# A change to a kernel

A Trainium2 kernel in raw Bass. Each change is traced through the code before it is run; then its result is given, and at the end why.

## The inputs

From the reference program:

~~~python
D_MODEL = 1024
BATCH = 1
SEQ = 1024
DEPTH = 1
EPS = 1e-6
MEM_LEN = 256
SSM_WIDTH = D_MODEL // 2
SSM_GROUP = 16
SSM_GROUPS = SSM_WIDTH // SSM_GROUP
SSM_STATE = 64
SGU_WIDTH = D_MODEL // 2
SGU_HEADS = 4
SGU_HEAD_DIM = SGU_WIDTH // SGU_HEADS
CHUNK = 128
XA_HEADS = 4
XA_HEAD_DIM = 128
XA_WIDTH = XA_HEADS * XA_HEAD_DIM
N_BRANCHES = 3
BRANCH_WIDTH = 512
IN_COLS = SSM_WIDTH + 2 * SGU_WIDTH + XA_WIDTH
N_GROUPS = 8
EXPERTS_PER_GROUP = 8
N_EXPERTS = N_GROUPS * EXPERTS_PER_GROUP
TOP_K = 2
D_FF_EXPERT = D_MODEL // 2
MOE_BLOCK = 128
kernel_name = "hybrid_s5_gmlp_memxattn_hmoe"
~~~

The reference program's inputs, by name, type and shape:

~~~text
x: float32 [1, 1024, 1024]
mem: float32 [1, 256, 1024]
g_mix: float32 [1, 1024]
g_mem: float32 [1, 1024]
w_in: float32 [1, 1024, 2048]
w_gate: float32 [1, 1024, 3072]
b_gate: float32 [1, 3072]
lam_re: float32 [1, 32, 64]
lam_im: float32 [1, 32, 64]
log_dt: float32 [1, 32]
b_re: float32 [1, 32, 64, 16]
b_im: float32 [1, 32, 64, 16]
c_re: float32 [1, 32, 16, 64]
c_im: float32 [1, 32, 16, 64]
d_skip: float32 [1, 512]
w_glu: float32 [1, 512, 1024]
b_glu: float32 [1, 1024]
g_sgu: float32 [1, 512]
w_spatial: float32 [1, 4, 128, 128]
b_spatial: float32 [1, 4, 128]
w_kv: float32 [1, 1024, 1024]
w_branch: float32 [1, 3, 512, 1024]
w_out: float32 [1, 1024, 1024]
g_ffn: float32 [1, 1024]
w_group: float32 [1, 1024, 8]
b_group: float32 [1, 8]
w_router: float32 [1, 1024, 64]
b_router: float32 [1, 64]
w1: float32 [1, 64, 1024, 512]
w3: float32 [1, 64, 1024, 512]
w2: float32 [1, 64, 512, 1024]
g_final: float32 [1024]
~~~

## The kernel

This version passes the check below. Parts that the changes do not touch are left out, as marked.

~~~python
from contextlib import ExitStack
import math
import concourse.bass as bass
from concourse import mybir
F32 = mybir.dt.float32
I32 = mybir.dt.int32
U32 = mybir.dt.uint32
ALU = mybir.AluOpType
ACT = mybir.ActivationFunctionType
AX = mybir.AxisListType
P = 128
D = 1024
KD = D // P
T = 1024
NT = T // P
HALF = 512
MEM = 256
NM = MEM // P
W = 512
KW = W // P
HEADS = 4
G = 32
GH = 16
NP_ = 64
PAIRS = G // 2
STEP = 8
CH = T // STEP
QUADS = 4
QP = PAIRS // QUADS
NG, PER = 8, 8
E = NG * PER
FF = 512
CAP = 64
SLOTS = 3
TURNS = -(-E // SLOTS)
UNITS = E + 2 * T // CAP
SLOT_UNITS = TURNS + 2 * T // CAP
ROUTES = E + NG
EPS = 1e-6
N_SSM, N_BIAS = 18, 6
UP_INC = 16 * 16
ANG, SIN, COS = 14, 30, 32
ROUND = 1.5 * 2 ** 23
TURN_MID = 0.0019350051879882812
TURN_LOW = 2 * math.pi - 6.28125 - TURN_MID
QK_SCALE = 128 ** -0.5
def bc(ap, axis, n):
    x = ap.unsqueeze(axis)
    shape = list(x.shape)
    shape[axis] = n
    return x.broadcast_to(shape)
class Steps:
    def __init__(self, eng, sem):
        self.eng, self.sem, self.base, self.n = eng, sem, 0, 0
    def __call__(self, ins):
        ins.then_inc(self.sem, 1)
        self.n += 1
        self.eng.wait_ge(self.sem, self.base + self.n)
    def enter(self, i, per):
        self.kept = self.base + self.n
        self.base, self.n = self.kept + i * per, 0
    def leave(self, turns, per):
        assert self.n == per, (self.n, per)
        self.base, self.n = self.kept + turns * per, 0
def program(nc, x, mem, g_mix, g_mem, w_in, w_gate, b_gate, lam_re, lam_im, log_dt, b_re, b_im,
# ... lines 66 to 68 left out
    with ctx:
        def sb(name, shape, dt=F32):
            return ctx.enter_context(nc.sbuf_tensor(name, shape, dt))
        def sem(name):
            return ctx.enter_context(nc.semaphore(name))
        act_bank = [ctx.enter_context(nc.psum_tensor(f"act_bank{i}", [P, 512], F32)) for i in range(4)]
        dve_bank = [ctx.enter_context(nc.psum_tensor(f"dve_bank{i}", [P, 512], F32)) for i in range(4)]
        norm_store = sb("norm_store", [P, KD * T])
        mid_store = sb("mid_store", [P, 8192])
        unit = {n: sb(f"unit{n}", [P, 4096]) for n in range(4, 11)}
        rows_in = [sb(f"rows_in{s}", [P, D]) for s in range(2)]
        rows_norm = [sb(f"rows_norm{s}", [P, D]) for s in range(2)]
        gain_a = sb("gain_a", [P, D])
# ... lines 82 to 92 left out
        meansq = sb("meansq", [P, 8])
        root = sb("root", [P, 8])
        var = sb("var", [P, 8])
        rstd = sb("rstd", [P, 8])
        consts = sb("consts", [P, 2])
# ... lines 98 to 102 left out
        spans = sb("spans", [1, 3, SLOTS * TURNS], I32)
        unit_tokens = sb("unit_tokens", [CAP, UNITS], I32)
        gather_idx = [sb(f"gather_idx{s}", [CAP, 1], I32) for s in range(SLOTS)]
        nT = norm_store[:, :].rearrange("p (k t) -> p k t", k=KD)
        nT_phase = norm_store[:, :].rearrange("p (k c s) -> p k s c", k=KD, s=STEP)
        h_rows = norm_store[:, :].rearrange("p (i d) -> p i d", i=NT)
        XC = mid_store[:, 0:4096].rearrange("c (g n) -> c g n", g=G)
        XC_phase = mid_store[:, 0:4096].rearrange("c (g s h) -> c s g h", g=G, s=STEP)
        YC_phase = mid_store[:, 4096:8192].rearrange("c (s w) -> c s w", s=STEP)
        YC = mid_store[:, 4096:8192].rearrange("c (s g j h) -> c g j s h", s=STEP, j=PAIRS, g=2)
        CO = [unit[n][:, 0:PAIRS * 9 * GH].rearrange("p (j t h) -> p j t h", j=PAIRS, t=9) for n in (4, 9)]
        bc_store = unit[4][:, 2304:2304 + 6 * 256].rearrange("p (n j h) -> p n j h", n=6, j=PAIRS)
        B_in = [bc_store[:, n] for n in (0, 1)]
# ... lines 116 to 127 left out
        KT = unit[10][0:GH, :].rearrange("h (g t) -> h g t", g=G)
        prep_tmp = unit[10][:, :]
        UT = [unit[10][:, 1024 * s:1024 * (s + 1)].rearrange("p (g c) -> p g c", g=2 * QP) for s in range(2)]
# ... lines 131 to 135 left out
        def tiles(n, k):
            return unit[n][:, :].rearrange("p (k n) -> p k n", k=k)
# ... lines 138 to 163 left out
        before = unit[10][:, 2560:2560 + (NT + 1) * E].rearrange("p (i e) -> p i e", i=NT + 1)
# ... lines 165 to 167 left out
        small = unit[10][:, 3456:3456 + 640]
        exp_out = unit[9][:, 3264:3336]
        cap_steps = small[:, 464:479]
        exp_in = small[:, 546:618]
        spatial_raw = mid_store[:, 0:512].rearrange("t (h s) -> t h s", h=HEADS)
        prep_phase_tmp = unit[10][:, 2048:4096]
        square_dump = rows_norm[0][:, 0:HALF]
        cmp_store = unit[9][:, 0:2048]
        def up(ap):
            return ap.rearrange("p (k h w n) -> p k h w n", k=4, h=2, w=2)
        w13 = [[up(unit[5][:, :]), up(unit[6][:, :])],
               [up(mid_store[:, 0:4096]), up(mid_store[:, 4096:8192])],
               [up(unit[8][:, :]), up(unit[9][:, :])]]
# ... lines 181 to 190 left out
        xf_dram = nc.dram_tensor("xf_rows", [T, D], F32, kind="Internal").ap()
        table_dram = nc.dram_tensor("unit_token_table", [CAP * UNITS, 1], I32, kind="Internal").ap()
        table_rows = table_dram.rearrange("(p n) a -> p (n a)", p=CAP)
        y_dram = nc.dram_tensor("unit_results", [UNITS * CAP, D], F32, kind="Internal").ap()
        act_filled, act_drained = sem("act_filled"), sem("act_drained")
        dve_filled, dve_drained = sem("dve_filled"), sem("dve_drained")
        act_step, dve_step, pool_step = sem("act_step"), sem("dve_step"), sem("pool_step")
        consts_made, masks_made = sem("consts_made"), sem("masks_made")
        x_loaded = [sem(f"x_loaded{s}") for s in range(2)]
        root_made = [sem(f"root_made{s}") for s in range(2)]
        row_normed = [sem(f"row_normed{s}") for s in range(2)]
        row_turned = [sem(f"row_turned{s}") for s in range(2)]
        gains_loaded, ssm_loaded, bias_loaded = sem("gains_loaded"), sem("ssm_loaded"), sem("bias_loaded")
        gain_loaded = {n: sem(f"gain_{n}_loaded") for n in ("mem", "ffn", "final", "spatial")}
        spatial_loaded, spatial_masked = sem("spatial_loaded"), sem("spatial_masked")
        idx_copied = [sem(f"idx_copied{s}") for s in range(SLOTS)]
# ... lines 207 to 222 left out
        per_slot = {n: [sem(f"{n}{s}") for s in range(SLOTS)] for n in
                    ("tok_gathered", "tok_turned", "xT_ready", "gu_ready", "silu_ready", "hid_ready",
                     "hid_turned", "hidT_ready", "y_ready", "y_drained", "y_stored")}
# ... lines 226 to 228 left out
        act_jobs, dve_jobs = {}, {}
        def plan(jobs, name, n):
            jobs[name] = sum(c for _, c in jobs.values()), n
# ... lines 232 to 241 left out
        def job(jobs, name, i=0):
            return jobs[name][0] + i
        def jobs_end(jobs, name):
            return jobs[name][0] + jobs[name][1]
        def out_job(i):
            return job(dve_jobs, "out", 3 * i - 1 if i else 0)
        def logits_job(i):
            return job(dve_jobs, "out", 3 * i + 4 if i < NT - 1 else 3 * i + 2)
        last_of = [max(e for e in range(E) if e % SLOTS == s) for s in range(SLOTS)]
        def each_unit(eng, body, numbered=False):
            def one(e, s, t):
                at = bass.ds(e, 1)
                first = eng.value_load(spans[0:1, 0, at], min_val=0, max_val=SLOT_UNITS)
                end = eng.value_load(spans[0:1, 1, at], min_val=0, max_val=SLOT_UNITS)
                if numbered:
                    shift = eng.value_load(spans[0:1, 2, at], min_val=0, max_val=UNITS)
                with eng.Fori(first, end) as c:
                    if numbered:
                        t = nc.s_assert_within(c + shift, 0, UNITS - 1, skip_runtime_bounds_check_because=(
                            "the units of all experts are at most UNITS"))
                    body(c, s, t)
            with eng.Fori(0, E // SLOTS) as t:
                for s in range(SLOTS):
                    one(t * SLOTS + s, s, t)
            for e in range(E // SLOTS * SLOTS, E):
                one(e, e % SLOTS, e // SLOTS)
        block = ctx.enter_context(nc.Block())
        @block.sync
        def _(sp):
            x_tiles = x[0].rearrange("(i p) d -> i p d", p=P)
            with sp.Fori(0, NT // 2) as t:
                for s in range(2):
                    sp.wait_ge(row_normed[s], t)
                    sp.dma_start(rows_in[s][:, :], x_tiles[bass.ds(2 * t + s, 1)].rearrange("i p d -> (i p) d")
                                 ).then_inc(x_loaded[s], 16)
            def columns(w, a, n):
                return w[:, a:a + n].rearrange("(k p) n -> p k n", p=P)
            sp.dma_start(w_ssm, columns(w_in[0], 0, W)).then_inc(w_loaded["ssm"], 16)
            sp.wait_ge(dve_drained, jobs_end(dve_jobs, "kernel"))
            sp.wait_ge(results_cleared, 16 * 4)
            for s in range(STEP):
# ... lines 283 to 292 left out
            for i in range(NM):
                sp.wait_ge(row_normed[i], NT // 2)
                sp.dma_start(rows_in[i][:, :], mem_tiles[i]).then_inc(x_loaded[i], 16)
            sp.wait_ge(dve_filled, jobs_end(dve_jobs, "glu_a"))
            sp.dma_start(w_v, columns(w_in[0], 2 * W, W)).then_inc(w_loaded["v"], 16)
# ... lines 298 to 301 left out
            def gate_weights(m, s):
                for i in range(3):
                    sp.dma_start(w_gate_s[s][:, :, i], m(gate_cols)[i]).then_inc(gate_loaded[s], 16)
            def branch_weights(m, s):
                for i in range(3):
                    sp.dma_start(w_br_s[s][:, i], m(branch_cols)[i]).then_inc(gate_loaded[s], 16)
# ... lines 308 to 319 left out
                    def tile_m(a):
                        return a[bass.ds(2 * t + s, 1)].rearrange("m i p k c -> (m i) p k c")
# ... lines 322 to 327 left out
            def expert_up(w_up, s):
                for z in range(2):
                    for n in range(2):
                        src = w_up[n].rearrange("e (z k p) (h n) -> (e z) p k h n", z=2, p=P, h=2)[z]
                        for k in range(4):
                            sp.dma_start(w13[s][z][:, k, :, n, :], src[:, k]).then_inc(up_loaded[s], 16)
            def expert_down(w_down, s):
                sp.dma_start(w2s[s], w_down.rearrange("e (k p) n -> p (e k) n", p=P)).then_inc(down_loaded[s], 16)
            def expert(at):
                return (w1[0][at], w3[0][at]), w2[0][at]
# ... lines 338 to 349 left out
            for i in range(2, NT):
                sp.wait_ge(dve_drained, out_job(i - 2) + 2)
                sp.dma_start(rows_in[i % 2][:, :], x_tiles[i]).then_inc(x_loaded[i % 2], 16)
            sp.wait_ge(dve_filled, out_job(NT - 1) + 2)
            up, down = expert(bass.ds(1, 1))
# ... lines 355 to 360 left out
            def refill(e, s):
                first = sp.value_load(spans[0:1, 0, bass.ds(e, 1)], min_val=0, max_val=SLOT_UNITS)
                up, down = expert(bass.ds(e, 1))
                sp.wait_ge(per_slot["gu_ready"][s], first)
                expert_up(up, s)
                sp.wait_ge(per_slot["y_ready"][s], first)
                expert_down(down, s)
            with sp.Fori(1, E // SLOTS) as t:
# ... lines 369 to 379 left out
        def _(pool):
            step = Steps(pool, pool_step)
            step(nc.gpsimd.memset(ident[:, :], 0.0))
            nc.gpsimd.affine_select(out=ident[:, :], in_=ident[:, :], compare_op=ALU.not_equal, fill=1.0, base=0,
                                    pattern=[[-1, P]], channel_multiplier=1).then_inc(consts_made, 1)
            nc.gpsimd.memset(consts[:, 0:1], EPS).then_inc(consts_made, 1)
            nc.gpsimd.memset(consts[:, 1:2], math.pi / 2).then_inc(consts_made, 1)
            nc.gpsimd.memset(unit[6][:, :], 0.0).then_inc(toep_cleared, 1)
            pool.wait_ge(toep_cleared, 1)
            pool.wait_ge(x_loaded[0], 16 * NT // 2)
            for z in range(2):
                rows = (E + z * (UNITS - E) // 2) * CAP
                for n in range(2):
                    a = rows + n * 4 * P
                    pool.dma_start(y_dram[a:a + 4 * P].rearrange("(p b) d -> p (b d)", p=P), unit[6][:, :]
                                   ).then_inc(results_cleared, 16)
# ... lines 396 to 399 left out
            for s in range(STEP):
                pool.wait_ge(act_drained, job(act_jobs, "ssm_proj", s) + 1)
                nc.gpsimd.tensor_tensor(YC_phase[:, s].rearrange("c (g h) -> c g h", g=G), XC_phase[:, s],
                                        lane_row[:, :].rearrange("c (g h) -> c g h", g=G), ALU.mult).then_inc(skip_made, 1)
            for s in range(2):
                pool.wait_ge(row_normed[s], NT // 2)
            pool.dma_start(gain_a[:, :], bc(g_ffn[0], 0, P)).then_inc(gain_loaded["ffn"], 16)
            pool.wait_ge(skip_made, STEP)
            pool.dma_start(lane_row[:, :], bc(b_spatial[0].rearrange("h t -> (h t)"), 0, P)
# ... lines 409 to 411 left out
            for s in range(2):
                pool.wait_ge(row_normed[s], NT // 2 + 1)
            pool.dma_start(gain_b[:, :], bc(g_final, 0, P)).then_inc(gain_loaded["final"], 16)
            pool.wait_ge(act_filled, jobs_end(act_jobs, "vm"))
# ... lines 416 to 420 left out
            with pool.Fori(0, KD // 2) as t:
                for s in range(2):
                    pool.wait_ge(act_drained, t * 12 + (job(act_jobs, "gates", 6 * s + 6) - 12))
                    nc.gpsimd.tensor_copy(gate_bias_now[:, s], gate_bias[:, :, bass.ds(2 * t + s, 1)].rearrange(
                        "p i m -> p (i m)")).then_inc(gate_bias_picked, 1)
# ... lines 426 to 441 left out
            pool.wait_ge(table_filled, 16 * 2 * NT)
            pool.dma_start(unit_tokens[:, :], table_rows).then_inc(tokens_loaded, 16)
            for s in range(2):
                pool.wait_ge(xf_stored[s], 16 * NT // 2)
            pool.wait_ge(act_filled, jobs_end(act_jobs, "xfT"))
            def gather(c, s, u):
                pool.wait_ge(per_slot["tok_turned"][s], c)
                pool.wait_ge(tokens_loaded, 16)
                nc.gpsimd.tensor_copy(gather_idx[s][:, :], unit_tokens[:, bass.ds(u, 1)]
                                      ).then_inc(idx_copied[s], 1)
                pool.wait_ge(idx_copied[s], c + 1)
                pool.nop(nofuse=True)
                pool.indirect_dma_start(xg[s][0:CAP, :], None, xf_dram,
                                        bass.IndirectOffsetOnAxis(ap=gather_idx[s][:, 0:1], axis=0)
                                        ).then_inc(per_slot["tok_gathered"][s], 16)
            each_unit(pool, gather, numbered=True)
            ends = [pool.value_load(spans[0:1, 1, e:e + 1], min_val=0, max_val=SLOT_UNITS) for e in last_of]
            for s in range(SLOTS):
                pool.wait_ge(per_slot["y_stored"][s], ends[s] * 32)
            pool.nop(nofuse=True)
            for i in range(NT):
                s = i % 2
                if i >= 2:
                    pool.wait_ge(pick_used, i - 1)
                for c in range(2):
# ... lines 467 to 470 left out
        def _(pe):
            def act_bank_for(n):
                if n >= 4:
                    pe.wait_ge(act_drained, n - 3)
                return act_bank[n % 4]
            def dve_bank_for(n):
                if n >= 4:
                    pe.wait_ge(dve_drained, n - 3)
                return dve_bank[n % 4]
            def accumulate(out_, pairs, first=True):
                for n, (stationary, moving) in enumerate(pairs):
                    ins = nc.tensor.matmul(out_, stationary, moving, start=first and n == 0,
                                           stop=n == len(pairs) - 1)
                return ins
            def turn(bank, blocks, rows=P):
                for n, block_ in enumerate(blocks):
                    ins = nc.tensor.transpose(bank[:, n * rows:(n + 1) * rows], block_, ident[0:rows, 0:rows])
                return ins
            pe.wait_ge(consts_made, 3)
            with pe.Fori(0, NT // 2) as t:
                for s in range(2):
                    pe.wait_ge(row_normed[s], t + 1)
                    pe.wait_ge(act_drained, t * 2)
                    pe.wait_ge(dve_drained, t * 2)
                    turn(act_bank[s], [rows_norm[s][:, k * P:(k + 1) * P] for k in range(4)]
                         ).then_inc(act_filled, 1)
                    turn(dve_bank[s], [rows_norm[s][:, k * P:(k + 1) * P] for k in range(4, 8)]
                         ).then_inc(dve_filled, 1)
            pe.wait_ge(act_drained, NT)
            pe.wait_ge(dve_drained, NT)
            pe.wait_ge(w_loaded["ssm"], 16)
            for s in range(STEP):
                bank = act_bank_for(job(act_jobs, "ssm_proj", s))
                ins = accumulate(bank[:, :], [(nT_phase[:, k, s], w_ssm[:, k]) for k in range(KD)])
                ins.then_inc(act_filled, 1)
            pe.wait_ge(ssm_loaded, 16 * N_SSM)
            bank = dve_bank_for(job(dve_jobs, "c"))
            turn(bank, [c_raw[:, n] for n in range(4)]).then_inc(dve_filled, 1)
            pe.wait_ge(tables_made, 1)
            for q in range(QUADS):
# ... lines 511 to 519 left out
            for n in range(8):
                bank = act_bank_for(job(act_jobs, "bin", n))
                turn(bank, [Lmat[r][:, 2 * n + j].rearrange("p t h -> p (t h)") for j in range(2) for r in range(2)]
                     ).then_inc(act_filled, 1)
            pe.wait_ge(act_drained, jobs_end(act_jobs, "bin"))
            for q in range(QUADS):
                for n in range(2):
                    bank = act_bank_for(job(act_jobs, "chunk_in", 2 * q + n))
                    turn(bank, [XC[:, PAIRS * n + QP * q + j] for j in range(QP)]).then_inc(act_filled, 1)
                pe.wait_ge(act_drained, job(act_jobs, "chunk_in", 2 * q + 1) + 1)
                for r in range(2):
                    bank = dve_bank_for(job(dve_jobs, "chunks", 4 * q + r))
# ... lines 532 to 597 left out
            def scores(i):
                for n in range(2):
                    bank = act_bank_for(job(act_jobs, "scores", 2 * i + n))
                    for h in range(2):
                        ins = nc.tensor.matmul(bank[:, h * MEM:(h + 1) * MEM], qT[:, 2 * n + h, i * P:(i + 1) * P],
                                               kT[:, 2 * n + h], start=True, stop=True)
                    ins.then_inc(act_filled, 1)
# ... lines 605 to 644 left out
            with pe.Fori(0, KD // 2) as t:
                for s in range(2):
                    pe.wait_ge(gate_loaded[s], (t + 1) * 96)
                    for z in range(2):
                        cols = slice(z * HALF, (z + 1) * HALF)
                        for i in range(3):
                            n = 6 * s + 3 * z + i
                            g = job(act_jobs, "gates", n)
                            pe.wait_ge(act_drained, t * 12 + (g - 3))
                            ins = accumulate(act_bank[g % 4][:, :], [(w_gate_s[s][:, k, i], nT[:, k, cols]) for k in range(KD)])
                            ins.then_inc(act_filled, 1)
# ... lines 656 to 663 left out
            def project(i):
                for z in range(2):
                    bank = dve_bank_for(out_job(i) + z)
                    ins = accumulate(bank[:, :], [(mergedT[:, k, i * P:(i + 1) * P],
                                                   w_out_s[k // 4][:, k % 4, z * HALF:(z + 1) * HALF]) for k in range(KD)])
                    ins.then_inc(dve_filled, 1)
            project(0)
            for i in range(NT):
# ... lines 672 to 674 left out
                for n in range(2):
                    bank = act_bank_for(job(act_jobs, "xfT", 2 * i + n))
                    ins = turn(bank, [rows_norm[i % 2][:, k * P:(k + 1) * P] for k in range(4 * n, 4 * n + 4)])
                    ins.then_inc(act_filled, 1)
                pe.wait_ge(act_drained, job(act_jobs, "xfT", 2 * i + 2))
                bank = dve_bank_for(logits_job(i))
                ins = accumulate(bank[:, 0:ROUTES], [(xfT[i % 2][:, k], w_route[:, k]) for k in range(KD)])
# ... lines 682 to 684 left out
            for n, stationary in enumerate((lower, ones)):
                bank = dve_bank_for(job(dve_jobs, "rank", n))
                nc.tensor.matmul(bank[:, :], stationary, both.rearrange("p i e -> p (i e)"), start=True, stop=True
                                 ).then_inc(dve_filled, 1)
            pe.wait_ge(dve_drained, jobs_end(dve_jobs, "rank"))
            pe.wait_ge(routed, 1)
            def work(c, s, t):
                pe.wait_ge(per_slot["tok_gathered"][s], (c + 1) * 16)
                pe.nop(nofuse=True)
                turn_to = dve_bank[0]
                for k in range(KD):
                    ins = nc.tensor.transpose(turn_to[:, k * CAP:(k + 1) * CAP], xg[s][0:CAP, k * P:(k + 1) * P],
                                              ident[0:CAP, 0:CAP])
                ins.then_inc(per_slot["tok_turned"][s], 1)
                pe.wait_ge(per_slot["xT_ready"][s], c + 1)
                pe.wait_ge(up_loaded[s], (t + 1) * UP_INC)
                for k in range(KD):
                    for h in range(2):
                        ins = nc.tensor.matmul(act_bank[0][h * CAP:(h + 1) * CAP, :], xT[:, k],
                                               w13[s][k // 4][:, k % 4, h].rearrange("p w n -> p (w n)"),
                                               start=k == 0, stop=k == KD - 1)
                ins.then_inc(per_slot["gu_ready"][s], 1)
                pe.wait_ge(per_slot["hid_ready"][s], c + 1)
                turn(dve_bank[1], [hid[:, j * P:(j + 1) * P] for j in range(2)]
                     ).then_inc(per_slot["hid_turned"][s], 1)
                pe.wait_ge(per_slot["hidT_ready"][s], c + 1)
                pe.wait_ge(down_loaded[s], (t + 1) * 16)
                pe.wait_ge(per_slot["y_drained"][s], c)
                for n in range(4):
                    h, j = n // 2, n % 2
                    for z in range(2):
                        ins = nc.tensor.matmul(act_bank[1 + s][z * CAP:(z + 1) * CAP, :],
                                               hidT[:, j, h * CAP:(h + 1) * CAP],
                                               w2s[s][:, n, z * HALF:(z + 1) * HALF], start=n == 0, stop=n == 3)
                ins.then_inc(per_slot["y_ready"][s], 1)
            each_unit(pe, work)
        @block.scalar
        def _(act):
            step = Steps(act, act_step)
            act.dma_start(gain_a[:, :], bc(g_mix[0], 0, P)).then_inc(gains_loaded, 16)
            for n, v in enumerate((lam_re, lam_im)):
                for g2 in range(2):
# ... lines 727 to 750 left out
            act.wait_ge(consts_made, 3)
            def drained(ins):
                ins.then_inc(act_drained, 1)
            def mean_root(src, dump, s, width=D):
                step(nc.scalar.activation(dump, src, ACT.Square, scale=width ** -0.5,
                                          accum_out=meansq[:, s:s + 1]))
                nc.scalar.activation(root[:, s:s + 1], meansq[:, s:s + 1], ACT.Sqrt, bias=consts[:, 0:1]
                                     ).then_inc(root_made[s], 1)
            with act.Fori(0, NT // 2) as t:
                step.enter(t, 2)
                for s in range(2):
                    act.wait_ge(x_loaded[s], (t + 1) * 16)
                    act.wait_ge(dve_filled, t * 2)
                    mean_root(rows_in[s][:, :], rows_norm[s][:, :], s)
                for s in range(2):
                    act.wait_ge(act_filled, t * 2 + (s + 1))
                    drained(nc.scalar.activation(nT[:, 0:4, bass.ds((t * 2 + s) * P, P)],
                                                 act_bank[s][:, :].rearrange("p (k t) -> p k t", k=4), ACT.Copy))
                step.leave(NT // 2, 2)
            def drain(name, i, dst, func=ACT.Copy, width=512, shape=None, bias=None):
                n = job(act_jobs, name, i)
                act.wait_ge(act_filled, n + 1)
                src = act_bank[n % 4][:, 0:width]
                if shape:
                    src = src.rearrange(shape[0], **shape[1])
                kw = {"bias": bias} if bias is not None else {}
                ins = nc.scalar.activation(dst, src, func, **kw)
                drained(ins)
                return ins
            for s in range(STEP):
                drain("ssm_proj", s, XC_phase[:, s], shape=("c (g h) -> c g h", dict(g=G)))
            act.wait_ge(sin_args, 1)
            nc.scalar.activation(lam_v[:, SIN:SIN + 2], lam_v[:, ANG:ANG + 2], ACT.Sin, scale=0.5
                                 ).then_inc(sin_made, 1)
            nc.scalar.activation(lam_v[:, COS:COS + 2], lam_v[:, ANG:ANG + 2], ACT.Sin, scale=0.5,
                                 bias=consts[:, 1:2]).then_inc(sin_made, 1)
            for n in range(8):
                drain("bin", n, BinT[:, 2 * n:2 * n + 2], shape=("p (j r q) -> p j r q", dict(j=2, r=2)))
# ... lines 789 to 803 left out
                m = n // 2
                if n >= 2:
                    act.wait_ge(dve_drained, job(dve_jobs, "glu_a", n - 2) + 1)
                drain("glu_b", n, glu_gate[n % 2], ACT.Sigmoid, bias=glu_bias[:, KW + m:KW + m + 1])
            act.wait_ge(dve_drained, jobs_end(dve_jobs, "glu_a"))
            for i in range(NM):
                act.wait_ge(x_loaded[i], 16 * (NT // 2 + 1))
                mean_root(rows_in[i][:, :], rows_norm[i][:, :], i)
            for i in range(NM):
                drain("mem", i, memT[:, 0:4, i * P:(i + 1) * P], shape=("p (k m) -> p k m", dict(k=4)))
            for h in range(HEADS):
                drain("k", h, kT[:, h], width=MEM)
            for i in range(NM):
                drain("vm", i, vm[:, i])
            act.wait_ge(row_normed[0], NT // 2 + 1)
            for i in range(NT):
                b = i % 2
# ... lines 821 to 833 left out
            act.wait_ge(dve_filled, jobs_end(dve_jobs, "attend"))
            act.wait_ge(act_drained, jobs_end(act_jobs, "v"))
            for i in range(NT):
                ins = nc.scalar.activation(square_dump, v_rows[:, i], ACT.Square, scale=W ** -0.5,
                                           accum_out=meansq[:, i:i + 1])
                step(ins)
            nc.scalar.activation(root[:, :], meansq[:, :], ACT.Sqrt, bias=consts[:, 0:1]).then_inc(v_root, 1)
            for n in range(2 * KW):
                m, z = n // 2, n % 2
# ... lines 843 to 854 left out
            for i in range(NT):
# ... lines 856 to 861 left out
                act.wait_ge(xf_made, i + 1)
                act.dma_start(xf_dram[i * P:(i + 1) * P], rows_norm[s][:, :]).then_inc(xf_stored[s], 16)
                for n in range(2):
                    if i >= 2:
                        act.wait_ge(dve_filled, logits_job(i - 2) + 1)
                    drain("xfT", 2 * i + n, xfT[s][:, 4 * n:4 * n + 4], shape=("p (k t) -> p k t", dict(k=4)))
            act.wait_ge(group_max, 1)
            nc.scalar.activation(exp_out, exp_in, ACT.Exp).then_inc(group_sum, 1)
            act.wait_ge(routed, 1)
            def unit_work(c, s, u):
                act.wait_ge(per_slot["gu_ready"][s], c + 1)
                nc.scalar.activation(silu_g, act_bank[0][:, 0:256], ACT.Silu).then_inc(per_slot["silu_ready"][s], 1)
                act.wait_ge(per_slot["y_ready"][s], c + 1)
                act.wait_ge(per_slot["y_stored"][s], c * 32)
                nc.scalar.activation(y_rows[s], act_bank[1 + s][:, :], ACT.Copy).then_inc(per_slot["y_drained"][s], 1)
                act.wait_ge(per_slot["y_drained"][s], c + 1)
                for z in range(2):
                    act.dma_start(y_dram[bass.ds(u * CAP, CAP), z * HALF:(z + 1) * HALF],
                                  y_rows[s][z * CAP:(z + 1) * CAP]).then_inc(per_slot["y_stored"][s], 16)
            each_unit(act, unit_work, numbered=True)
            for i in range(NT):
                s = i % 2
# ... lines 884 to 891 left out
        def _(dve):
            v = nc.vector
            step = Steps(dve, dve_step)
            def inverse_root(a, b):
                at = slice(a, b)
                step(v.tensor_scalar(var[:, at], meansq[:, at], EPS, None, ALU.add))
                step(v.reciprocal(rstd[:, at], root[:, at]))
                step(v.tensor_tensor(var[:, at], var[:, at], rstd[:, at], ALU.mult))
                step(v.tensor_tensor(var[:, at], var[:, at], rstd[:, at], ALU.mult))
                step(v.tensor_scalar(var[:, at], var[:, at], -0.5, 1.5, ALU.mult, ALU.add))
                step(v.tensor_tensor(rstd[:, at], rstd[:, at], var[:, at], ALU.mult))
            def norm(dst, src, s, gain):
                return v.scalar_tensor_tensor(out=dst, in0=src, scalar=rstd[:, s:s + 1], in1=gain,
                                              op0=ALU.mult, op1=ALU.mult)
            dve.wait_ge(gains_loaded, 16)
            with dve.Fori(0, NT // 2) as t:
                step.enter(t, 12)
                for s in range(2):
                    dve.wait_ge(root_made[s], t + 1)
                    inverse_root(s, s + 1)
                    norm(rows_norm[s][:, :], rows_in[s][:, :], s, gain_a[:, :]).then_inc(row_normed[s], 1)
                for s in range(2):
                    dve.wait_ge(dve_filled, t * 2 + (s + 1))
                    v.tensor_copy(nT[:, 4:8, bass.ds((t * 2 + s) * P, P)],
                                  dve_bank[s][:, :].rearrange("p (k t) -> p k t", k=4)).then_inc(dve_drained, 1)
                step.leave(NT // 2, 12)
            def drain(name, i, emit):
                n = job(dve_jobs, name, i)
                dve.wait_ge(dve_filled, n + 1)
                return emit(dve_bank[n % 4]).then_inc(dve_drained, 1)
            def L(n, m=1):
                return lam_v[:, n] if m == 1 else lam_v[:, n:n + m]
            def tt(o, a, b, op):
                step(v.tensor_tensor(o, a, b, op))
            def ts(o, a, s1, op0, s2=None, op1=None):
                step(v.tensor_scalar(o, a, s1, s2, op0, op1) if op1 is not None else v.tensor_scalar(o, a, s1, None, op0))
            def mac(o, a, s, b, op0=ALU.mult, op1=ALU.add):
                step(v.scalar_tensor_tensor(out=o, in0=a, scalar=s, in1=b, op0=op0, op1=op1))
# ... lines 930 to 980 left out
            def complex_mul(o, a, b, tmp, conj_a=False):
                tt(tmp[0], a[0], b[0], ALU.mult)
                tt(tmp[1], a[1], b[1], ALU.mult)
                tt(tmp[2], a[0], b[1], ALU.mult)
                tt(tmp[3], a[1], b[0], ALU.mult)
                tt(o[0], tmp[0], tmp[1], ALU.add if conj_a else ALU.subtract)
                tt(o[1], tmp[2], tmp[3], ALU.subtract if conj_a else ALU.add)
            def lane_tmp(n, shape):
                size = math.prod(shape[1:])
                names = "abcd"[:len(shape) - 1]
                flat = prep_tmp[:, n * 1024:n * 1024 + size]
                return flat.rearrange(f"p ({' '.join(names)}) -> p {' '.join(names)}",
                                      **{k: s for k, s in zip(names, shape[1:])})
# ... lines 994 to 1092 left out
            for n in range(8):
                m, z = n // 2, n % 2
                k = job(dve_jobs, "glu_a", n)
                dve.wait_ge(act_drained, job(act_jobs, "glu_b", n) + 1)
                dve.wait_ge(dve_filled, k + 1)
                v.scalar_tensor_tensor(out=yT[0][:, m, z * HALF:(z + 1) * HALF], in0=dve_bank[k % 4][:, :],
                                       scalar=glu_bias[:, m:m + 1], in1=glu_gate[n % 2], op0=ALU.add, op1=ALU.mult
                                       ).then_inc(dve_drained, 1)
            dve.wait_ge(gain_loaded["mem"], 16)
            for i in range(NM):
                dve.wait_ge(root_made[i], NT // 2 + 1)
                inverse_root(i, i + 1)
                norm(rows_norm[i][:, :], rows_in[i][:, :], i, gain_b[:, :]).then_inc(row_normed[i], 1)
            for i in range(NM):
                drain("mem", i, lambda bank: v.tensor_copy(memT[:, 4:8, i * P:(i + 1) * P],
                                                           bank[:, :].rearrange("p (k m) -> p k m", k=4)))
            for n in range(2 * HEADS):
                drain("q", n, lambda bank: v.tensor_copy(qT[:, n // 2, (n % 2) * HALF:(n % 2 + 1) * HALF], bank[:, :]))
            def maxima(i):
                b = i % 2
                for n in range(2):
                    k = job(act_jobs, "scores", 2 * i + n)
                    dve.wait_ge(act_filled, k + 1)
                    step(v.tensor_reduce(soft[:, b, 2, 2 * n:2 * n + 2],
                                         act_bank[k % 4][:, :].rearrange("p (h m) -> p h m", h=2), AX.X, ALU.max))
                v.tensor_scalar(soft[:, b, 0], soft[:, b, 2], -QK_SCALE, None, ALU.mult).then_inc(max_made, 1)
                dve.wait_ge(max_made, i + 1)
            maxima(0)
            for i in range(NT):
                b = i % 2
                if i + 1 < NT:
                    maxima(i + 1)
                dve.wait_ge(act_drained, job(act_jobs, "scores", 2 * i + 2))
                step(v.reciprocal(soft[:, b, 2], soft[:, b, 1]))
                v.tensor_tensor(probs[b], probs[b], bc(soft[:, b, 2], 2, MEM), ALU.mult).then_inc(probs_made, 1)
# ... lines 1128 to 1137 left out
            dve.wait_ge(gain_loaded["spatial"], 16)
            dve.wait_ge(act_drained, jobs_end(act_jobs, "u"))
            for i in range(NT):
                k = job(dve_jobs, "mixing", i)
# ... lines 1142 to 1150 left out
            with dve.Fori(0, KD // 2) as t:
                step.enter(t, 4)
                for s in range(2):
                    for z in range(2):
                        for i in range(3):
                            n = 6 * s + 3 * z + i
                            g, b = job(act_jobs, "gates", n), job(dve_jobs, "branches", n)
                            dve.wait_ge(dve_filled, t * 12 + (b + 1))
                            dve.wait_ge(act_drained, t * 12 + (g + 1))
                            v.tensor_tensor(parts[i], dve_bank[b % 4][:, :], gates[n % 4], ALU.mult
                                            ).then_inc(dve_drained, 1)
# ... lines 1162 to 1164 left out
                            "p m t -> p (m t)"), parts[0], parts[2], ALU.add).then_inc(merged, 1)
                        dve.wait_ge(merged, t * 4 + (2 * s + z + 1))
                step.leave(KD // 2, 4)
            dve.wait_ge(gain_loaded["ffn"], 16)
            def residual(i):
                s = i % 2
                dve.wait_ge(x_loaded[s], 16 * (NT // 2 + 2 + i // 2))
                for z in range(2):
                    n = out_job(i) + z
                    dve.wait_ge(dve_filled, n + 1)
                    cols = slice(z * HALF, (z + 1) * HALF)
                    v.tensor_tensor(h_rows[:, i, cols], dve_bank[n % 4][:, :], rows_in[s][:, cols], ALU.add
                                    ).then_inc(dve_drained, 1)
            residual(0)
            for i in range(NT):
                s = i % 2
                dve.wait_ge(root_made[s], NT // 2 + 2 + i // 2)
                inverse_root(s, s + 1)
                norm(rows_norm[s][:, :], h_rows[:, i], s, gain_a[:, :]).then_inc(xf_made, 1)
                if i + 1 < NT:
                    residual(i + 1)
                n = logits_job(i)
                dve.wait_ge(dve_filled, n + 1)
# ... lines 1188 to 1191 left out
            def S(n, m=1):
                a = small[:, NT * n:NT * (n + m)]
                return a
            def first_index(dst, values, top, iota, tmp):
                n = values.shape[2]
                tt(tmp, values, bc(top, 2, n), ALU.is_lt)
                step(v.scalar_tensor_tensor(out=tmp, in0=tmp, scalar=1000.0, in1=bc(iota, 1, NT),
                                            op0=ALU.mult, op1=ALU.add))
                step(v.tensor_reduce(dst, tmp, AX.X, ALU.min))
# ... lines 1201 to 1266 left out
            step(v.tensor_reduce(gsum, exp_out[:, 0:64].rearrange("p (i g) -> p i g", i=NT), AX.X, ALU.add))
            mac(den, ratio, 1.0, gsum, ALU.add, ALU.mult)
            step(v.reciprocal(choice_w[:, 0], den))
            tt(choice_w[:, 1], choice_w[:, 0], ratio, ALU.mult)
            v.tensor_copy(route_mark[:, :], choice_w[:, 0, 0:1]).then_inc(routed, 1)
            def unit_work(c, s, t):
                dve.wait_ge(per_slot["tok_turned"][s], c + 1)
                v.tensor_copy(xT, dve_bank[0][:, :].rearrange("p (k t) -> p k t", k=KD)
                              ).then_inc(per_slot["xT_ready"][s], 1)
                dve.wait_ge(per_slot["silu_ready"][s], c + 1)
                v.tensor_tensor(hid, silu_g, act_bank[0][:, 256:512], ALU.mult).then_inc(per_slot["hid_ready"][s], 1)
                dve.wait_ge(per_slot["hid_turned"][s], c + 1)
                v.tensor_copy(hidT, dve_bank[1][:, 0:256].rearrange("p (j t) -> p j t", j=2)
                              ).then_inc(per_slot["hidT_ready"][s], 1)
            each_unit(dve, unit_work)
            dve.wait_ge(gain_loaded["final"], 16)
            for i in range(NT):
# ... lines 1284 to 1290 left out
                if i >= 2:
                    dve.wait_ge(out_stored[s], 16 * (i // 2))
                norm(mix_out[s], h_rows[:, i], s, gain_b[:, :]).then_inc(out_made, 1)
_INS = ["x", "mem", "g_mix", "g_mem", "w_in", "w_gate", "b_gate", "lam_re", "lam_im", "log_dt", "b_re", "b_im",
        "c_re", "c_im", "d_skip", "w_glu", "b_glu", "g_sgu", "w_spatial", "b_spatial", "w_kv", "w_branch",
        "w_out", "g_ffn", "w_group", "b_group", "w_router", "b_router", "w1", "w3", "w2", "g_final"]
def kernel(**inputs):
# ... lines 1298 to 1302 left out
    for name in _INS:
        a = np.ascontiguousarray(inputs[name])
        arrays[f"in_{name}"] = a
        args.append(nc.dram_tensor(f"in_{name}", a.shape, mybir.dt.from_np(a.dtype), kind="ExternalInput").ap())
    args.append(nc.dram_tensor("out_0", (1, T, D), F32, kind="ExternalOutput").ap())
# ... lines 1308 to 1310 left out
~~~

## The check

Each version is built for the chip and then run in the instruction-level simulator with its race detector on. The run must end, and the outputs must be finite and agree with the reference within bounds. A version can fail by a data race, a semaphore race, a deadlock, NaN or inf, wrong values, a read of memory that it has not written, or a refusal by the build. The simulator fills memory that was never written with NaN and refuses most reads of bytes that still belong to an earlier tile.

## Change 1, to the kernel above

~~~diff
--- before.py
+++ after.py
@@ -106,6 +106,7 @@
         nT = norm_store[:, :].rearrange("p (k t) -> p k t", k=KD)
         nT_phase = norm_store[:, :].rearrange("p (k c s) -> p k s c", k=KD, s=STEP)
         h_rows = norm_store[:, :].rearrange("p (i d) -> p i d", i=NT)
+        x_rows = mid_store[:, :].rearrange("p (i d) -> p i d", i=NT)
         XC = mid_store[:, 0:4096].rearrange("c (g n) -> c g n", g=G)
         XC_phase = mid_store[:, 0:4096].rearrange("c (g s h) -> c s g h", g=G, s=STEP)
         YC_phase = mid_store[:, 4096:8192].rearrange("c (s w) -> c s w", s=STEP)
@@ -171,6 +172,7 @@
         exp_in = small[:, 546:618]
         spatial_raw = mid_store[:, 0:512].rearrange("t (h s) -> t h s", h=HEADS)
         prep_phase_tmp = unit[10][:, 2048:4096]
+        square_x = [b[:, :] for b in rows_norm]
         square_dump = rows_norm[0][:, 0:HALF]
         cmp_store = unit[9][:, 0:2048]
         def up(ap):
@@ -197,6 +199,7 @@
         act_step, dve_step, pool_step = sem("act_step"), sem("dve_step"), sem("pool_step")
         consts_made, masks_made = sem("consts_made"), sem("masks_made")
         x_loaded = [sem(f"x_loaded{s}") for s in range(2)]
+        x_root, x_row_loaded = sem("x_root"), [sem(f"x_row{i}_loaded") for i in range(NT)]
         root_made = [sem(f"root_made{s}") for s in range(2)]
         row_normed = [sem(f"row_normed{s}") for s in range(2)]
         row_turned = [sem(f"row_turned{s}") for s in range(2)]
@@ -269,11 +272,8 @@
         @block.sync
         def _(sp):
             x_tiles = x[0].rearrange("(i p) d -> i p d", p=P)
-            with sp.Fori(0, NT // 2) as t:
-                for s in range(2):
-                    sp.wait_ge(row_normed[s], t)
-                    sp.dma_start(rows_in[s][:, :], x_tiles[bass.ds(2 * t + s, 1)].rearrange("i p d -> (i p) d")
-                                 ).then_inc(x_loaded[s], 16)
+            for i in range(NT):
+                sp.dma_start(x_rows[:, i], x_tiles[i]).then_inc(x_row_loaded[i], 16)
             def columns(w, a, n):
                 return w[:, a:a + n].rearrange("(k p) n -> p k n", p=P)
             sp.dma_start(w_ssm, columns(w_in[0], 0, W)).then_inc(w_loaded["ssm"], 16)
@@ -386,7 +386,7 @@
             nc.gpsimd.memset(consts[:, 1:2], math.pi / 2).then_inc(consts_made, 1)
             nc.gpsimd.memset(unit[6][:, :], 0.0).then_inc(toep_cleared, 1)
             pool.wait_ge(toep_cleared, 1)
-            pool.wait_ge(x_loaded[0], 16 * NT // 2)
+            pool.wait_ge(x_row_loaded[NT - 1], 16)
             for z in range(2):
                 rows = (E + z * (UNITS - E) // 2) * CAP
                 for n in range(2):
@@ -445,7 +445,7 @@
                 pool.wait_ge(xf_stored[s], 16 * NT // 2)
             pool.wait_ge(act_filled, jobs_end(act_jobs, "xfT"))
             def gather(c, s, u):
-                pool.wait_ge(per_slot["tok_turned"][s], c)
+                pool.wait_ge(per_slot["tok_turned"][s], c + 1)
                 pool.wait_ge(tokens_loaded, 16)
                 nc.gpsimd.tensor_copy(gather_idx[s][:, :], unit_tokens[:, bass.ds(u, 1)]
                                       ).then_inc(idx_copied[s], 1)
@@ -457,7 +457,7 @@
             each_unit(pool, gather, numbered=True)
             ends = [pool.value_load(spans[0:1, 1, e:e + 1], min_val=0, max_val=SLOT_UNITS) for e in last_of]
             for s in range(SLOTS):
-                pool.wait_ge(per_slot["y_stored"][s], ends[s] * 32)
+                pool.wait_ge(per_slot["y_stored"][s], ends[s] * 32 + 32)
             pool.nop(nofuse=True)
             for i in range(NT):
                 s = i % 2
@@ -487,15 +487,12 @@
                     ins = nc.tensor.transpose(bank[:, n * rows:(n + 1) * rows], block_, ident[0:rows, 0:rows])
                 return ins
             pe.wait_ge(consts_made, 3)
-            with pe.Fori(0, NT // 2) as t:
-                for s in range(2):
-                    pe.wait_ge(row_normed[s], t + 1)
-                    pe.wait_ge(act_drained, t * 2)
-                    pe.wait_ge(dve_drained, t * 2)
-                    turn(act_bank[s], [rows_norm[s][:, k * P:(k + 1) * P] for k in range(4)]
-                         ).then_inc(act_filled, 1)
-                    turn(dve_bank[s], [rows_norm[s][:, k * P:(k + 1) * P] for k in range(4, 8)]
-                         ).then_inc(dve_filled, 1)
+            for i in range(NT):
+                pe.wait_ge(row_normed[i % 2], i // 2 + 1)
+                bank = act_bank_for(job(act_jobs, "x", i))
+                turn(bank, [x_rows[:, i, k * P:(k + 1) * P] for k in range(4)]).then_inc(act_filled, 1)
+                bank = dve_bank_for(job(dve_jobs, "x", i))
+                turn(bank, [x_rows[:, i, k * P:(k + 1) * P] for k in range(4, 8)]).then_inc(dve_filled, 1)
             pe.wait_ge(act_drained, NT)
             pe.wait_ge(dve_drained, NT)
             pe.wait_ge(w_loaded["ssm"], 16)
@@ -688,6 +685,8 @@
                                  ).then_inc(dve_filled, 1)
             pe.wait_ge(dve_drained, jobs_end(dve_jobs, "rank"))
             pe.wait_ge(routed, 1)
+            for s in range(SLOTS):
+                pe.sem_inc(per_slot["tok_turned"][s], 1)
             def work(c, s, t):
                 pe.wait_ge(per_slot["tok_gathered"][s], (c + 1) * 16)
                 pe.nop(nofuse=True)
@@ -709,7 +708,7 @@
                      ).then_inc(per_slot["hid_turned"][s], 1)
                 pe.wait_ge(per_slot["hidT_ready"][s], c + 1)
                 pe.wait_ge(down_loaded[s], (t + 1) * 16)
-                pe.wait_ge(per_slot["y_drained"][s], c)
+                pe.wait_ge(per_slot["y_drained"][s], c + 1)
                 for n in range(4):
                     h, j = n // 2, n % 2
                     for z in range(2):
@@ -756,17 +755,6 @@
                                           accum_out=meansq[:, s:s + 1]))
                 nc.scalar.activation(root[:, s:s + 1], meansq[:, s:s + 1], ACT.Sqrt, bias=consts[:, 0:1]
                                      ).then_inc(root_made[s], 1)
-            with act.Fori(0, NT // 2) as t:
-                step.enter(t, 2)
-                for s in range(2):
-                    act.wait_ge(x_loaded[s], (t + 1) * 16)
-                    act.wait_ge(dve_filled, t * 2)
-                    mean_root(rows_in[s][:, :], rows_norm[s][:, :], s)
-                for s in range(2):
-                    act.wait_ge(act_filled, t * 2 + (s + 1))
-                    drained(nc.scalar.activation(nT[:, 0:4, bass.ds((t * 2 + s) * P, P)],
-                                                 act_bank[s][:, :].rearrange("p (k t) -> p k t", k=4), ACT.Copy))
-                step.leave(NT // 2, 2)
             def drain(name, i, dst, func=ACT.Copy, width=512, shape=None, bias=None):
                 n = job(act_jobs, name, i)
                 act.wait_ge(act_filled, n + 1)
@@ -777,6 +765,16 @@
                 ins = nc.scalar.activation(dst, src, func, **kw)
                 drained(ins)
                 return ins
+            for q in range(2):
+                tiles_ = range(4 * q, 4 * q + 4)
+                for i in tiles_:
+                    act.wait_ge(x_row_loaded[i], 16)
+                    step(nc.scalar.activation(square_x[i % 2], x_rows[:, i], ACT.Square, scale=D ** -0.5,
+                                              accum_out=meansq[:, i:i + 1]))
+                at = slice(4 * q, 4 * q + 4)
+                nc.scalar.activation(root[:, at], meansq[:, at], ACT.Sqrt, bias=consts[:, 0:1]).then_inc(x_root, 1)
+            for i in range(NT):
+                drain("x", i, nT[:, 0:4, i * P:(i + 1) * P], shape=("p (k t) -> p k t", dict(k=4)))
             for s in range(STEP):
                 drain("ssm_proj", s, XC_phase[:, s], shape=("c (g h) -> c g h", dict(g=G)))
             act.wait_ge(sin_args, 1)
@@ -807,7 +805,7 @@
                 drain("glu_b", n, glu_gate[n % 2], ACT.Sigmoid, bias=glu_bias[:, KW + m:KW + m + 1])
             act.wait_ge(dve_drained, jobs_end(dve_jobs, "glu_a"))
             for i in range(NM):
-                act.wait_ge(x_loaded[i], 16 * (NT // 2 + 1))
+                act.wait_ge(x_loaded[i], 16)
                 mean_root(rows_in[i][:, :], rows_norm[i][:, :], i)
             for i in range(NM):
                 drain("mem", i, memT[:, 0:4, i * P:(i + 1) * P], shape=("p (k m) -> p k m", dict(k=4)))
@@ -868,13 +866,16 @@
             act.wait_ge(group_max, 1)
             nc.scalar.activation(exp_out, exp_in, ACT.Exp).then_inc(group_sum, 1)
             act.wait_ge(routed, 1)
+            for s in range(SLOTS):
+                act.sem_inc(per_slot["y_drained"][s], 1)
+                act.sem_inc(per_slot["y_stored"][s], 32)
             def unit_work(c, s, u):
                 act.wait_ge(per_slot["gu_ready"][s], c + 1)
                 nc.scalar.activation(silu_g, act_bank[0][:, 0:256], ACT.Silu).then_inc(per_slot["silu_ready"][s], 1)
                 act.wait_ge(per_slot["y_ready"][s], c + 1)
-                act.wait_ge(per_slot["y_stored"][s], c * 32)
+                act.wait_ge(per_slot["y_stored"][s], c * 32 + 32)
                 nc.scalar.activation(y_rows[s], act_bank[1 + s][:, :], ACT.Copy).then_inc(per_slot["y_drained"][s], 1)
-                act.wait_ge(per_slot["y_drained"][s], c + 1)
+                act.wait_ge(per_slot["y_drained"][s], c + 2)
                 for z in range(2):
                     act.dma_start(y_dram[bass.ds(u * CAP, CAP), z * HALF:(z + 1) * HALF],
                                   y_rows[s][z * CAP:(z + 1) * CAP]).then_inc(per_slot["y_stored"][s], 16)
@@ -904,21 +905,18 @@
                 return v.scalar_tensor_tensor(out=dst, in0=src, scalar=rstd[:, s:s + 1], in1=gain,
                                               op0=ALU.mult, op1=ALU.mult)
             dve.wait_ge(gains_loaded, 16)
-            with dve.Fori(0, NT // 2) as t:
-                step.enter(t, 12)
-                for s in range(2):
-                    dve.wait_ge(root_made[s], t + 1)
-                    inverse_root(s, s + 1)
-                    norm(rows_norm[s][:, :], rows_in[s][:, :], s, gain_a[:, :]).then_inc(row_normed[s], 1)
-                for s in range(2):
-                    dve.wait_ge(dve_filled, t * 2 + (s + 1))
-                    v.tensor_copy(nT[:, 4:8, bass.ds((t * 2 + s) * P, P)],
-                                  dve_bank[s][:, :].rearrange("p (k t) -> p k t", k=4)).then_inc(dve_drained, 1)
-                step.leave(NT // 2, 12)
             def drain(name, i, emit):
                 n = job(dve_jobs, name, i)
                 dve.wait_ge(dve_filled, n + 1)
                 return emit(dve_bank[n % 4]).then_inc(dve_drained, 1)
+            for q in range(2):
+                dve.wait_ge(x_root, q + 1)
+                inverse_root(4 * q, 4 * q + 4)
+                for i in range(4 * q, 4 * q + 4):
+                    norm(x_rows[:, i], x_rows[:, i], i, gain_a[:, :]).then_inc(row_normed[i % 2], 1)
+            for i in range(NT):
+                drain("x", i, lambda bank: v.tensor_copy(nT[:, 4:8, i * P:(i + 1) * P],
+                                                         bank[:, :].rearrange("p (k t) -> p k t", k=4)))
             def L(n, m=1):
                 return lam_v[:, n] if m == 1 else lam_v[:, n:n + m]
             def tt(o, a, b, op):
@@ -1100,7 +1098,7 @@
                                        ).then_inc(dve_drained, 1)
             dve.wait_ge(gain_loaded["mem"], 16)
             for i in range(NM):
-                dve.wait_ge(root_made[i], NT // 2 + 1)
+                dve.wait_ge(root_made[i], 1)
                 inverse_root(i, i + 1)
                 norm(rows_norm[i][:, :], rows_in[i][:, :], i, gain_b[:, :]).then_inc(row_normed[i], 1)
             for i in range(NM):
@@ -1168,7 +1166,7 @@
             dve.wait_ge(gain_loaded["ffn"], 16)
             def residual(i):
                 s = i % 2
-                dve.wait_ge(x_loaded[s], 16 * (NT // 2 + 2 + i // 2))
+                dve.wait_ge(x_loaded[s], 16 * (2 + i // 2))
                 for z in range(2):
                     n = out_job(i) + z
                     dve.wait_ge(dve_filled, n + 1)
@@ -1178,7 +1176,7 @@
             residual(0)
             for i in range(NT):
                 s = i % 2
-                dve.wait_ge(root_made[s], NT // 2 + 2 + i // 2)
+                dve.wait_ge(root_made[s], 2 + i // 2)
                 inverse_root(s, s + 1)
                 norm(rows_norm[s][:, :], h_rows[:, i], s, gain_a[:, :]).then_inc(xf_made, 1)
                 if i + 1 < NT:
@@ -1270,7 +1268,7 @@
             tt(choice_w[:, 1], choice_w[:, 0], ratio, ALU.mult)
             v.tensor_copy(route_mark[:, :], choice_w[:, 0, 0:1]).then_inc(routed, 1)
             def unit_work(c, s, t):
-                dve.wait_ge(per_slot["tok_turned"][s], c + 1)
+                dve.wait_ge(per_slot["tok_turned"][s], c + 2)
                 v.tensor_copy(xT, dve_bank[0][:, :].rearrange("p (k t) -> p k t", k=KD)
                               ).then_inc(per_slot["xT_ready"][s], 1)
                 dve.wait_ge(per_slot["silu_ready"][s], c + 1)
~~~

### Trace

1. Hunks, in order.
- `x_rows`: a view of all of `mid_store`, 8 rows of 1024 fp32 per partition.
- `square_x`: the two `rows_norm` buffers as dumps.
- New semaphores `x_root` and eight `x_row_loaded`.
- SP: eight unconditional loads into `x_rows` replace the loop into `rows_in`.
- Pool: `x_row_loaded[NT - 1]` replaces the `x_loaded[0]` wait.
- Pool gather: `tok_turned` wait is now `c + 1`. The tail wait on `y_stored` grows by 32.
- PE: the x transposes are unrolled, read `x_rows` and rotate four banks per side.
- PE: primes `tok_turned` by 1. Its `y_drained` wait is now `c + 1`.
- ACT: the loop becomes squares, two batched roots and eight drains. `y_drained` is primed by 1 and `y_stored` by 32, with matching waits.
- DVE: the loop becomes two batched inverse roots, in-place norms and drains. Its `tok_turned` wait is now `c + 2`.
- Constants on `x_loaded` and `root_made` drop by 4 loop trips.

2. Loading and squaring. SP writes row i with `.then_inc(x_row_loaded[i], 16)`, and ACT waits 16 on that same row. Each semaphore has one DMA, so 16 means the full landing. The rows span 8*1024 = 8192 fp32, exactly the width of `mid_store`. ACT squares i=0 into `rows_norm[0]`, i=1 into `rows_norm[1]`, i=2 into `rows_norm[0]` again. `step` waits for completion of each, so the reused dump is ordered. `meansq[:, i:i + 1]` reaches column 7 of `[P, 8]`. The root of columns 0:4 follows four completed steps, and 4:8 follows the next four. The bias `consts[:, 0:1]` is covered by the retained `act.wait_ge(consts_made, 3)`.

3. Is the in-place norm safe against the square's read? DVE waits `x_root` 1, then 2. The Sqrt that increments it is issued after every square of the batch has completed, so DVE writes rows 0..3 only after ACT has read them. `inverse_root(0, 4)` and `(4, 8)` stay inside `var`, `rstd` and `root`, and each sub-step waits. `norm(x_rows[:, i], x_rows[:, i], i, ...)` takes `rstd` column i. Output and in0 coincide exactly. The Trainium skill's VectorE page warns of partial overlap in 2-port modes, which belong to single-source operations; here there are two tensor inputs and no shift. `gains_loaded` still precedes it.

4. PE handshakes. `row_normed[i % 2]` receives rows 0,2,4,6 or 1,3,5,7. Row 0 waits 1, row 3 waits 2, row 7 waits 4. Each side ends at 4 = NT//2, which later waits expect. The removed loop's waits protected `rows_norm` from overwrite during transpose and bank reuse. The first is unnecessary because PE now reads `x_rows`. For banks, with the "x" jobs first, row 4 takes bank 0 after drained count 1, and row 7 takes bank 3 after count 4. The drains wait filled counts 1 to 8. The plan entries for "x" are in left-out lines; the following `act_drained, NT` and the later job numbers already leave room for eight such jobs, but the printed lines do not show the key.

5. Could these streams deadlock? ACT issues all eight squares and both roots before its drains, depending only on DMA. DVE issues both norm batches before its drains, depending on ACT. PE may stop at row 4 until a drain, and both engines reach their drains without needing row 4. This closes.

6. Reuse of `mid_store`. ACT's `ssm_proj` drains write `XC_phase` over columns 0:4096. They wait for matmuls that PE issues after all x transposes and after `act_drained` and `dve_drained` reach NT. DVE's norms precede the transposes through `row_normed`. Pool's `YC_phase` write waits for the ssm drains, so columns 4096:8192 are equally ordered. `spatial_raw` and `w13[1]` load later in roles that depend on freed XC/YC, but their exact waits are partly left out. Early loads of SSM parameters on ACT's queue, and their buffers, are left out as well; the printed views put B in `unit[4]`.

7. Counters reduced. `rows_in` has no earlier user, and the memory loads make `x_loaded[i]` 16; ACT waits 16. `root_made[i]` becomes 1 and DVE waits 1. Residual row 0 waits 32, row 3 waits 48, row 7 waits 80: the memory load plus loads i//2+1. The old value for row 7 was 144, minus four removed trips of 16 gives 80. `root_made` for row 7 waits 5: one memory root plus four. The norm dumps for memory write `rows_norm` after all earlier ACT squares in step order.

8. Steps bookkeeping. ACT's old loop used 4*2 = 8 steps and the new one has 8. DVE's old loop used 4*12 = 48; the new one uses 2*6 = 12. `Steps` computes targets from its own counter, and later `enter` takes the current base, so no fixed target is stranded.

9. Token semaphore by hand. After priming, `tok_turned[s]` is 1. Gather c=0 waits 1; transposes make 2; DVE c=0 waits 2. Gather c=1 waits 2, meaning one turn done. For a middle c=5, the gather needs 6 and DVE needs 7. Can priming be mistaken for a turn? DVE's `c + 2` excludes it. `sem_inc` is a sequencer action and here proves no turn complete, but it stands only for an empty buffer. A cycle is also absent: PE primes after `routed`, which DVE gives before units begin, and Pool's printed gather is not needed for `routed`.

10. Result semaphores. `y_drained`: PE waits 1 at c=0, 2 at c=1; ACT's own completion wait is `c + 2`, so the store cannot begin on the priming alone. `y_stored`: primed 32, unit c=0 waits 32, two half stores raise it to 64, c=1 waits 64. The last total is `ends[s] * 32 + 32`; a slot with no unit meets 32 from priming.

11. Is `act.sem_inc(per_slot["y_stored"][s], 32)` legal on a semaphore DMAs use? The Trainium skill's DMA page advises a dedicated semaphore that is 0 at first DMA use. This departs from that. Arithmetically every increment and threshold is a multiple of 16, priming precedes the stores on the same ACT stream, and each wait needs the complete total. Whether a builder refuses the mixture is not shown, so it remains the main residual risk, together with the unseen semaphore total (nine are added).

12. Pool's start. The wait on `x_row_loaded[NT - 1]` merely delays the result clears, whose source has its own `toep_cleared` wait. SP's later wait on `results_cleared` needs nothing circular.

13. Weighing. No printed line yields a race, stall or wrong threshold. The riskiest new access is the in-place norm inside `mid_store`, closed by `x_root`, `row_normed` and the two NT drain waits before the XC writes. The primed DMA semaphore and unseen early tenants of `mid_store` leave doubt. The forecast is a pass.

Verdict before the run: it passes the check (chance of passing: 71 in 100).

### Result

The version passed the check.

## Why change 1 passed

A near version failed with a semaphore race:

~~~text
SemaphoreRace: Activation (I-3125) waits for semaphore $109 x_loaded0 >= 16, which can be met by SP (I-52) (incremented it to 16) and also by SP (I-58) (incremented it to 64): on hardware the wait may pass after either.
~~~

From that version to this one:

~~~diff
--- before.py
+++ after.py
@@ -200,5 +200,5 @@
         consts_made, masks_made = sem("consts_made"), sem("masks_made")
         x_loaded = [sem(f"x_loaded{s}") for s in range(2)]
-        x_root = sem("x_root")
+        x_root, x_row_loaded = sem("x_root"), [sem(f"x_row{i}_loaded") for i in range(NT)]
         root_made = [sem(f"root_made{s}") for s in range(2)]
         row_normed = [sem(f"row_normed{s}") for s in range(2)]
@@ -274,5 +274,5 @@
             x_tiles = x[0].rearrange("(i p) d -> i p d", p=P)
             for i in range(NT):
-                sp.dma_start(x_rows[:, i], x_tiles[i]).then_inc(x_loaded[i % 2], 16)
+                sp.dma_start(x_rows[:, i], x_tiles[i]).then_inc(x_row_loaded[i], 16)
             def columns(w, a, n):
                 return w[:, a:a + n].rearrange("(k p) n -> p k n", p=P)
@@ -387,5 +387,5 @@
             nc.gpsimd.memset(unit[6][:, :], 0.0).then_inc(toep_cleared, 1)
             pool.wait_ge(toep_cleared, 1)
-            pool.wait_ge(x_loaded[0], 16 * NT // 2)
+            pool.wait_ge(x_row_loaded[NT - 1], 16)
             for z in range(2):
                 rows = (E + z * (UNITS - E) // 2) * CAP
@@ -769,5 +769,5 @@
                 tiles_ = range(4 * q, 4 * q + 4)
                 for i in tiles_:
-                    act.wait_ge(x_loaded[i % 2], 16 * (i // 2 + 1))
+                    act.wait_ge(x_row_loaded[i], 16)
                     step(nc.scalar.activation(square_x[i % 2], x_rows[:, i], ACT.Square, scale=D ** -0.5,
                                               accum_out=meansq[:, i:i + 1]))
@@ -806,5 +806,5 @@
             act.wait_ge(dve_drained, jobs_end(dve_jobs, "glu_a"))
             for i in range(NM):
-                act.wait_ge(x_loaded[i], 16 * (NT // 2 + 1))
+                act.wait_ge(x_loaded[i], 16)
                 mean_root(rows_in[i][:, :], rows_norm[i][:, :], i)
             for i in range(NM):
@@ -1167,5 +1167,5 @@
             def residual(i):
                 s = i % 2
-                dve.wait_ge(x_loaded[s], 16 * (NT // 2 + 2 + i // 2))
+                dve.wait_ge(x_loaded[s], 16 * (2 + i // 2))
                 for z in range(2):
                     n = out_job(i) + z
~~~

The load hunk was the easiest place to break. Eight row loads are issued with no wait between them: `sp.dma_start(x_rows[:, i], x_tiles[i]).then_inc(x_row_loaded[i], 16)`. One semaphore per row keeps each wait exact, since 16 on `x_row_loaded[i]` can come only from row i.

The near version used `x_loaded[i % 2]`. Rows 0, 2, 4 and 6 then raise `x_loaded0` to 16, 32, 48 and 64 while in flight together. The message names a wait for 16 that SP (I-52), at 16, or SP (I-58), at 64, may meet. Those are likely the loads of rows 0 and 6, and the wait is likely `act.wait_ge(x_loaded[i % 2], 16 * (i // 2 + 1))` at i = 0.

The rule comes from the message and from the Trainium skill's DMA page: a DMA's engines finish independently, so two DMAs in flight on one semaphore can fill a count before the earlier one has landed. ACT could then square a row not fully loaded, on a chip too (not run there).

The earlier kernel also shared `x_loaded[s]`, but `sp.wait_ge(row_normed[s], t)` held each load until the previous row in the same buffer had been consumed. This change removes that wait.

The trace in hindsight. Step 2 decided it: "Each semaphore has one DMA, so 16 means the full landing." It did not mention that the removed `row_normed` wait had made sharing safe before.

Step 5 is false where it says ACT's squares and roots run "depending only on DMA"; ACT also waits `consts_made` for 3, which Pool's first instructions supply, so no cycle follows.

Step 4 (the "x" plan entries), step 6 (early users of `mid_store`) and step 11 (the semaphore total) rested on left-out lines. The pass settles these for the build and the simulator, and shows that priming `y_stored` by 32 before its DMAs is accepted there. The DMA page asks for 0 at first DMA use; that priming on a chip is not run.

To carry over. When a change removes the wait between loads that share a semaphore, check that each load now in flight has its own semaphore, or that every increment a wait does not count is ordered after that wait or after the increments it counts.
